# A change to a kernel

A Trainium2 kernel in Tile. Each change is traced through the code before it is run; then its result is given, and at the end why.

## The inputs

From the reference program:

~~~python
D_MODEL = 1024
BATCH = 1
SEQ = 128
DEPTH = 2
DEC_BATCH = 1
DEC_SEQ = 1024
PAST_LEN = 256
F32 = jnp.float32
GRID_W = 64
N_HEADS = 8
N_KV = 2
HEAD_DIM = 64
Q_GROUP = N_HEADS // N_KV
ATT_WIDTH = N_HEADS * HEAD_DIM
KV_WIDTH = N_KV * HEAD_DIM
ROPE_AXIS_DIM = HEAD_DIM // 2
ROPE_THETA = 10000.0
Q_BLOCK = 128
SC_WIDTH = D_MODEL - ATT_WIDTH
CONV_WIDTH = 3
C_HEADS = 8
C_DK = D_MODEL // C_HEADS
C_DV = D_MODEL // C_HEADS
C_WIDTH = C_HEADS * C_DK
CHUNK = 32
D_FF = 2816
N_ATTN_LAYERS = (DEPTH + 1) // 2
N_REC_LAYERS = DEPTH // 2
EVEN_IN_WIDTH = ATT_WIDTH + 2 * KV_WIDTH + 3 * SC_WIDTH
EVEN_SPLITS = (ATT_WIDTH, ATT_WIDTH + KV_WIDTH, ATT_WIDTH + 2 * KV_WIDTH,
               ATT_WIDTH + 2 * KV_WIDTH + SC_WIDTH, ATT_WIDTH + 2 * KV_WIDTH + 2 * SC_WIDTH)
ALPHA = (2 * DEPTH) ** 0.25
BETA = (8 * DEPTH) ** -0.25
EPS = 1e-6
kernel_name = 'hybrid_diffusion_prefix_trunk_step'
_drawn_inputs = setup_inputs
def setup_inputs(seed: int = 0) -> dict:
    key = jax.random.key(seed)
    ks = jax.random.split(key, 25)
    def nrm(idx, shape, scale):
        return jax.random.normal(ks[idx], shape, F32) * scale
    d_in = D_MODEL ** -0.5
    return {
        'x_prompt': nrm(0, (BATCH, SEQ, D_MODEL), 1.0),
        'x_sample': nrm(1, (DEC_BATCH, DEC_SEQ, D_MODEL), 1.0),
        'cache_k': nrm(2, (DEC_BATCH, N_ATTN_LAYERS, PAST_LEN, N_KV, HEAD_DIM), 1.0),
        'cache_v': nrm(3, (DEC_BATCH, N_ATTN_LAYERS, PAST_LEN, N_KV, HEAD_DIM), 1.0),
        'state_hgrn': nrm(4, (DEC_BATCH, N_REC_LAYERS, 2, C_HEADS, C_DK, C_DV), 0.5),
        'c': nrm(5, (DEC_BATCH, D_MODEL), 1.0),
        'c_ctx': nrm(6, (D_MODEL,), 1.0),
        'w_mod': nrm(7, (DEPTH, D_MODEL, 6 * D_MODEL), 0.5 * d_in),
        'b_mod': nrm(8, (DEPTH, 6 * D_MODEL), 0.02),
        'ln1_g': 1.0 + nrm(9, (DEPTH, D_MODEL), 0.02),
        'ln1_b': nrm(10, (DEPTH, D_MODEL), 0.02),
        'ln2_g': 1.0 + nrm(11, (DEPTH, D_MODEL), 0.02),
        'ln2_b': nrm(12, (DEPTH, D_MODEL), 0.02),
        'attn_w_in': nrm(13, (N_ATTN_LAYERS, D_MODEL, EVEN_IN_WIDTH), d_in),
        'attn_q_gain': 1.0 + nrm(14, (N_ATTN_LAYERS, HEAD_DIM), 0.02),
        'attn_k_gain': 1.0 + nrm(15, (N_ATTN_LAYERS, HEAD_DIM), 0.02),
        'sconv_w': nrm(16, (N_ATTN_LAYERS, CONV_WIDTH, SC_WIDTH), CONV_WIDTH ** -0.5),
        'attn_w_out': nrm(17, (N_ATTN_LAYERS, ATT_WIDTH + SC_WIDTH, D_MODEL), (ATT_WIDTH + SC_WIDTH) ** -0.5 * BETA),
        'hgrn_w_in': nrm(18, (N_REC_LAYERS, D_MODEL, 5 * C_WIDTH), d_in),
        'hgrn_lb_logits': nrm(19, (DEPTH, 2, C_WIDTH), 0.5),
        'hgrn_norm_g': 1.0 + nrm(20, (N_REC_LAYERS, C_DV), 0.02),
        'hgrn_w_out': nrm(21, (N_REC_LAYERS, C_WIDTH, D_MODEL), C_WIDTH ** -0.5 * BETA),
        'ffn_w_up': nrm(22, (DEPTH, D_MODEL, 2 * D_FF), d_in),
        'ffn_conv_w': nrm(23, (DEPTH, CONV_WIDTH, 2 * D_FF), CONV_WIDTH ** -0.5),
        'ffn_w_down': nrm(24, (DEPTH, D_FF, D_MODEL), D_FF ** -0.5 * BETA),
    }
def setup_inputs(seed=0):
    import zlib
    import numpy as np
    out = dict(_drawn_inputs(seed))
    spreads = {}
    factors = {'cache_k': 8.0,
     'cache_v': 8.0,
     'state_hgrn': 8.0,
     'attn_q_gain': 8.0,
     'attn_k_gain': 9.023,
     'hgrn_norm_g': 48.764}
    for name, (base, spread) in spreads.items():
        noise = np.random.default_rng([zlib.crc32(name.encode()), seed]).standard_normal(out[name].shape)
        drawn = base * np.exp(spread * noise) if base else spread * noise
        out[name] = jnp.asarray(drawn.astype(out[name].dtype))
    for name, factor in factors.items():
        out[name] = (out[name] * factor).astype(out[name].dtype)
    return out
~~~

## The kernel

This version passes the check below. Parts that the changes do not touch are left out, as marked.

~~~python
from contextlib import ExitStack
import numpy as np
import concourse.bass as bass
import concourse.tile as tile
from concourse import mybir
from concourse.masks import make_identity
F32 = mybir.dt.float32
F32R = mybir.dt.float32r
U8 = mybir.dt.uint8
I32 = mybir.dt.int32
AF = mybir.ActivationFunctionType
ALU = mybir.AluOpType
ET = mybir.EngineType
# ... lines 14 to 16 left out
D = 1024
KT = 8
NT = 9
NTOK = 1152
# ... lines 21 to 25 left out
GRID_W = 64
HD = 64
PW = 1160
IW = 388
OW = 386
SW = 3 * OW
DCH = [(0, 384), (384, 384), (768, 386)]
DEV = [
    [(0, 0, 0, 128), (1, 129, 128, 255)],
    [(1, 384, 383, 384)],
    [(1, 768, 767, 385)],
]
GSEG = [
    [(0, 0, 1, 128), (1, 128, 130, 256)],
    [(1, 384, 386, 384)],
    [(1, 768, 770, 384)],
]
FGROUPS = [[0, 1], [2, 3, 4, 5], [6, 7, 8, 9], [10, 11, 12, 13], [14, 15, 16, 17], [18, 19, 20, 21]]
def r32(ap):
    return ap.bitcast(F32)
def oidx(t):
    return 0 if t == 0 else 129 + 128 * (t - 1)
def hsegs(c, padded):
# ... lines 49 to 54 stand in the diff
    def __init__(self, halves):
        self.halves = halves
    def ks(self, k, kk, c0, n):
        return self.halves[k // 4][:, k % 4:k % 4 + kk, c0:c0 + n]
    def k(self, k, c0, n):
        return self.halves[k // 4][:, k % 4, c0:c0 + n]
def build(tc, ins, outs, consts):
    nc = tc.nc
    ctx = ExitStack()
    mm = nc.tensor.matmul
    cst = ctx.enter_context(tc.tile_pool(name="cst", reuse_waits="tile", bufs=1))
    wp = ctx.enter_context(tc.tile_pool(name="wp", reuse_waits="tile", bufs=1))
    hp = ctx.enter_context(tc.tile_pool(name="hp", reuse_waits="tile", bufs=1))
    def mm3(ps, l, r, start, stop):
        mm(ps, l[0], r[0], start=start, stop=False)
        mm(ps, l[0], r[1], start=False, stop=False)
        mm(ps, l[1], r[0], start=False, stop=stop)
    def wload(src, a, b):
        n = a * b
        raw = wp.tile([P, 1024], F32, tag="wraw", bufs=2, name="wraw")
        hi = wp.tile([P, 1024], F32R, tag="whi", bufs=3, name="whi")
        lo = wp.tile([P, 1024], F32R, tag="wlo", bufs=3, name="wlo")
        nc.sync.dma_start(raw[:, :n].rearrange("p (a b) -> p a b", b=b), src)
        nc.scalar.activation(hi[:, :n], raw[:, :n], AF.Copy)
# ... lines 79 to 83 left out
    def zero_pads(t, cols=((0, 1), (129, 130), (1154, PW))):
        for a, b in cols:
# ... lines 86 to 101 left out
    def mod_col(l, cond, j, k):
        return mods[:, l, cond, j * KT + k:j * KT + k + 1]
    def mod_chunk(l, f0, psp, tag):
        wm = ins["w_mod"][l].rearrange("(k p) f -> p k f", p=P)
        acc = accp.tile([P, 2, 512], F32, tag="macc", name="macc")
        for kk in range(0, KT, 2):
            raw = accp.tile([P, 1024], F32, tag="mraw", bufs=mbufs, name="mraw")
            nc.sync.dma_start(raw.rearrange("p (a b) -> p a b", b=512), wm[:, kk:kk + 2, f0:f0 + 512])
            for k in (kk, kk + 1):
                r = raw[:, (k - kk) * 512:(k - kk + 1) * 512]
                for cond in range(2):
                    if k == 0:
                        nc.vector.tensor_scalar(acc[:, cond, :], r, sil[:, cond, k:k + 1], None, op0=ALU.mult)
                    else:
                        nc.vector.scalar_tensor_tensor(acc[:, cond, :], r, sil[:, cond, k:k + 1],
                                                       acc[:, cond, :], op0=ALU.mult, op1=ALU.add)
        def finish():
            c0 = f0 // P
            for cond in range(2):
                ps = psp.tile([P, 512], F32, tag=tag, name="mps")
                for f in range(4):
                    nc.tensor.transpose(ps[:, f * P:(f + 1) * P], acc[:, cond, f * P:(f + 1) * P], ident)
                m = mods[:, l, cond, c0:c0 + 4]
# ... lines 125 to 131 left out
    def new_h(padded=True):
        hT = tuple(Halves([hp.tile([P, 4, PW], F32R, tag=f"h{q}{a}", name=f"h{q}{a}") for a in range(2)])
                   for q in range(2))
        if padded:
            for t in hT:
                for half in t.halves:
                    zero_pads(half)
        return hT
    def ln_scales(l, i):
# ... lines 141 to 143 left out
        for cond in range(2):
            o = hgb[:, l, i, cond]
            nc.vector.tensor_scalar(o[:, 1, :], mods[:, m, cond, (j + 1) * KT:(j + 2) * KT], 1.0, None, op0=ALU.add)
            nc.vector.tensor_tensor(o[:, 0, :], o[:, 1, :], g, op=ALU.mult)
            nc.vector.tensor_tensor(o[:, 1, :], o[:, 1, :], b, op=ALU.mult)
            nc.vector.tensor_tensor(o[:, 1, :], o[:, 1, :], mods[:, m, cond, j * KT:(j + 1) * KT], op=ALU.add)
    def ln_group(c, y, l, i, tbank, bank, xn_tile, small, tmp=None, hT=None, segs=None, resid=None, final=None):
        xns = ln_stats(c, y, tbank, xn_tile, small, resid, final)
        if final is None:
            ln_out(c, y, l, i, xns, bank, tmp, hT, segs)
    def ln_stats(c, y, tbank, xn_tile, small, resid=None, final=None):
        xns = []
        for t in range(3 * c, 3 * c + 3):
            xn = xn_tile(t)
            st = small.tile([P, 2, 6], F32, tag="bst", bufs=3, name="bst")
            mv = small.tile([P, 4], F32, tag="bmv", bufs=3, name="bmv")
            rr = resid(t) if resid is not None else None
            srcs = [None, None]
            for hf in range(2):
                ps = tbank()
                for k in range(4):
                    nc.tensor.transpose(ps[:, k * P:(k + 1) * P], y[:, 4 * hf + k, t * P:(t + 1) * P], ident)
                half = xn[:, hf * 512:(hf + 1) * 512]
                if rr is not None:
                    nc.vector.scalar_tensor_tensor(half, rr[:, hf * 512:(hf + 1) * 512], ALPHA, ps,
                                                   op0=ALU.mult, op1=ALU.add)
                    srcs[hf] = half
                else:
                    srcs[hf] = ps
                nc.vector.bn_stats(st[:, hf, :], srcs[hf])
            nc.vector.bn_aggr(mv[:, 0:2], st)
            nc.vector.tensor_scalar(mv[:, 2:3], mv[:, 1:2], EPS, None, op0=ALU.add)
            nc.gpsimd.tensor_tensor(mv[:, 2:3], mv[:, 2:3], mhalf[:, 0:1], op=ALU.pow)
            nc.vector.scalar_tensor_tensor(mv[:, 3:4], mv[:, 0:1], -1.0, mv[:, 2:3],
                                           op0=ALU.mult, op1=ALU.mult)
            if rr is not None:
                srcs = [xn]
            w = D // len(srcs)
            for a, src in enumerate(srcs):
                nc.scalar.activation(xn[:, a * w:(a + 1) * w], src, AF.Identity, bias=mv[:, 3:4], scale=mv[:, 2:3])
            if final is None:
                xns.append(xn)
            else:
                g, b, dst = final
                nc.vector.tensor_tensor(xn, xn, g, op=ALU.mult)
# ... lines 189 to 195 stand in the diff
            t2 = tmp()[:, :768].rearrange("p (a b) -> p a b", b=384)
            for k in (k0, k0 + 1):
                ps = bank()
                for q in range(3):
                    nc.tensor.transpose(ps[:, q * P:(q + 1) * P], xns[q][:, k * P:(k + 1) * P], ident)
# ... lines 201 to 212 stand in the diff
            off = 0
            for cond, h0, n in segs:
                hi = hT[0].ks(k0, 2, h0, n)
                lo = hT[1].ks(k0, 2, h0, n)
                nc.scalar.activation(hi, t2[:, :, off:off + n], AF.Copy)
                nc.gpsimd.tensor_tensor(lo, t2[:, :, off:off + n], r32(hi), op=ALU.subtract)
                off += n
    qk = ExitStack()
    pu = qk.enter_context(tc.tile_pool(name="puA", reuse_waits="tile", bufs=1, space=PSUM))
    w_in = ins["attn_w_in"][0]
    hT = new_h()
    def bank(name):
        return pd.tile([P, 512], F32, tag="d", name=name)
    with ExitStack() as st:
        pd = st.enter_context(tc.tile_pool(name="pdS", reuse_waits="tile", bufs=5, space=PSUM))
        sp = st.enter_context(tc.tile_pool(name="sp", reuse_waits="tile", bufs=1))
        rA = sp.tile([P, P], F32, name="rA")
        rB = sp.tile([P, P], F32, name="rB")
        rC = sp.tile([P, 3, P], F32, name="rC")
        for t in (rA, rB, rC):
# ... lines 233 to 238 left out
        ps = bank("psA")
# ... lines 240 to 248 left out
        def load_x(q):
            cols = slice(q * 256, (q + 1) * 256)
            xq.append(sp.tile([P, NT, 256], F32, tag="xq", bufs=3, name="xq"))
            nc.sync.dma_start(xq[q][:, 1:, :], ins["x_sample"][0].rearrange("(t p) d -> p t d", p=P)[:, :, cols])
            nc.sync.dma_start(xq[q][:, 0, :], ins["x_prompt"][0][:, cols])
        psk = pu.tile([P, 3, 512], F32, tag="u", name="psu")
        wm = ins["w_mod"][0].rearrange("(k p) (j f) -> p k j f", p=P, j=6)
        def modulation(b):
            parts = []
            for a in range(2):
# ... lines 259 to 264 left out
                nc.scalar.activation(hi, r3, AF.Copy)
                nc.vector.tensor_tensor(lo, r3, r32(hi), op=ALU.subtract)
                parts.append((hi, lo))
            psr = bank("psr")
# ... lines 269 to 274 left out
            nc.scalar.activation(row, psr[0:4, 0:256], AF.Copy)
# ... lines 276 to 283 left out
        def modulate(b):
            ht = sp.tile([P, NTOK], F32, tag="ht", bufs=2, name="ht")
            for c in (2, 1, 0):
                ps = bank("psx")
# ... lines 288 to 290 left out
                for cond, y0, h0, n in GSEG[c]:
                    nc.vector.tensor_scalar(ht[:, y0:y0 + n], ps[:, y0 - 384 * c:y0 - 384 * c + n],
                                            s1[:, cond, b:b + 1], mod_col(0, cond, 0, b), op0=ALU.mult, op1=ALU.add)
                    hi = hT[0].k(b, h0, n)
                    nc.scalar.activation(hi, ht[:, y0:y0 + n], AF.Copy)
                    nc.gpsimd.tensor_tensor(hT[1].k(b, h0, n), ht[:, y0:y0 + n], r32(hi), op=ALU.subtract)
            for c in (2, 1, 0):
                a = 1 + c * OW
                mm3(psk[:, c, :OW], (wkey[0][:, b, :], wkey[1][:, b, :]), (hT[0].k(b, a, OW), hT[1].k(b, a, OW)),
# ... lines 300 to 316 left out
        ps = bank("psB")
# ... lines 318 to 320 left out
        ps = bank("psC")
# ... lines 322 to 346 left out
    def feature(pu, col, n_in, col0):
        w = wload(wcols(w_in, col), KT, P)
        ps = pu.tile([P, 3, 512], F32, tag="u", name="psu")
        for c in (2, 1, 0):
            a = col0 + c * OW
            for k in range(KT):
                mm3(ps[:, c, :n_in], (w[0][:, k, :], w[1][:, k, :]),
                    (hT[0].k(k, a, n_in), hT[1].k(k, a, n_in)), k == 0, k == KT - 1)
        return ps
    with ExitStack() as st:
        wk = st.enter_context(tc.tile_pool(name="wk", reuse_waits="tile", bufs=1))
# ... lines 358 to 373 left out
        def put_keys(n, k3):
# ... lines 375 to 386 left out
            nc.scalar.activation(kst[:, :, n * P:(n + 1) * P], pt.rearrange("p (a b) -> p a b", b=P), AF.Copy)
        def put_values(n, nt, v):
            v4 = v.rearrange("p (t h d) -> p t h d", h=2, d=HD)
            for kv in range(2):
                nc.scalar.activation(vst[:, n:n + nt, kv, 0, :], v4[:, :, kv, :], AF.Copy)
# ... lines 392 to 395 left out
        for j in (4, 5, 0, 1, 2, 3):
            ps = psk if j == 4 else feature(pus[(j + 1) % 2], j * P, OW, 1)
            fT = work([P, SW], "fT")
            nc.scalar.activation(fT.rearrange("p (a b) -> p a b", b=OW), ps[:, :, :OW], AF.Copy)
# ... lines 400 to 403 left out
            for c in (2, 1, 0):
# ... lines 405 to 411 left out
                t0, n, off = (1, 2, P) if c == 0 else (3 * c, 3, 0)
                m = n * P
                if j == 5:
                    vv = work([P, 384], "sq")
                    nc.scalar.activation(vv, pt[:, :384], AF.Copy)
# ... lines 417 to 419 left out
                    put_values(t0 - 1, n, vv[:, off:off + m])
# ... lines 421 to 424 left out
                nc.scalar.activation(qn, pt[:, :384], AF.Copy)
# ... lines 426 to 438 left out
                t2 = work([P, 384], "t2")
                nc.vector.tensor_tensor(t1[:, :m], qn[:, off:off + m],
                                        ctab[:, t0 - 1:t0 - 1 + n, :].rearrange("p t d -> p (t d)"), op=ALU.mult)
                x4 = qn[:, off:off + m].rearrange("p (g s d) -> p g s d", s=2, d=16)
                s4 = stab[:, t0 - 1:t0 - 1 + n, :].rearrange("p t d -> p (t d)").rearrange(
                    "p (g s d) -> p g s d", s=2, d=16)
                o4 = t2[:, :m].rearrange("p (g s d) -> p g s d", s=2, d=16)
                for s in range(2):
                    nc.gpsimd.tensor_tensor(o4[:, :, s, :], x4[:, :, 1 - s, :], s4[:, :, s, :], op=ALU.mult)
                if j == 4:
                    nc.vector.tensor_tensor(kn[:, t0:t0 + n, :], t1[:, :m].rearrange("p (t d) -> p t d", d=P),
                                            t2[:, :m].rearrange("p (t d) -> p t d", d=P), op=ALU.add)
                    if c == 0:
                        nc.sync.dma_start(outs[2][0, 0].rearrange("t h d -> t (h d)"), qn[:, 0:P])
                        nc.scalar.activation(kn[:, 0, :], qn[:, 0:P], AF.Copy)
# ... lines 454 to 456 left out
                else:
                    dst = qtok[:, :, j * P:(j + 1) * P]
                    if c == 0:
                        nc.scalar.activation(dst[:, 0, :], qn[:, 0:P], AF.Copy)
                    nc.vector.tensor_tensor(dst[:, t0:t0 + n, :], t1[:, :m].rearrange("p (t d) -> p t d", d=P),
                                            t2[:, :m].rearrange("p (t d) -> p t d", d=P), op=ALU.add)
    sp_ = ap.enter_context(tc.tile_pool(name="scp", reuse_waits="tile", bufs=1))
    sc32 = sp_.tile([P, 4, SW], F32, name="sc32")
    with ExitStack() as st:
        wk = st.enter_context(tc.tile_pool(name="wkc", reuse_waits="tile", bufs=1))
# ... lines 467 to 469 left out
        for j in range(4):
# ... lines 471 to 473 left out
            nc.scalar.activation(cg, ps[:, :, :IW], AF.Copy)
# ... lines 475 to 479 left out
            yv = wk.tile([P, 3, OW], F32, tag="cg", bufs=2, name="yv")
            nc.scalar.activation(yv, pr[:, :, 1:1 + OW], AF.Copy, scale=cw[1])
            nc.vector.scalar_tensor_tensor(yv, pr[:, :, 0:OW], cw[0], yv, op0=ALU.mult, op1=ALU.add)
            nc.vector.scalar_tensor_tensor(yv, pr[:, :, 2:2 + OW], cw[2], yv, op0=ALU.mult, op1=ALU.add)
            mod_finish()
            if j < 2:
                mod_chunk(*mod_todo.pop(0), pd, "d")
            ps = feature(pu, 768 + j * P, OW, 1)
            nc.vector.tensor_tensor(sc32[:, j, :].rearrange("p (a b) -> p a b", b=OW), ps[:, :, :OW], yv,
                                    op=ALU.mult)
        mod_finish()
    rhsa = [hp.tile([P, 4, PW], F32R, tag=f"h{q}0", name=f"ra{q}") for q in range(2)]
    pmem = [hp.tile([P, 4 * PW], F32, tag=f"h{q}1", name=f"pm{q}") for q in range(2)]
    with ExitStack() as st:
        at = st.enter_context(tc.tile_pool(name="at", reuse_waits="tile", bufs=1))
        pB = st.enter_context(tc.tile_pool(name="pB", reuse_waits="tile", bufs=8, space=PSUM))
        def bank(name):
            return pB.tile([P, 512], F32, tag="b", name=name)
        for t in rhsa:
            zero_pads(t, ((128, 129), (1153, SW)))
        I2 = at.tile([P, HD], F32, name="I2")
        nc.vector.tensor_tensor(I2, ident[:, 0:HD], ident[:, HD:P], op=ALU.add)
        pslot = [pmem[q][:, a * 1280:(a + 1) * 1280] for a in range(3) for q in range(2)]
        pslot += [at.tile([P, 1280], F32, name=f"pslot{a}") for a in range(2)]
        turn = {"p": 0, "kt": 0}
        groups = [(t, kv) for t in (8, 7, 6, 5, 4, 3, 0, 2, 1) for kv in range(2)]
        pieces = [(g, n) for g, (t, kv) in enumerate(groups) for n in range(10 if t else 1)]
        steps = pieces
        LEAD = 15
        qsts, rss, atts, Pss, pos, PTs, pts = {}, {}, {}, {}, {}, {}, {}
        exps, later = [], {}
        def at_step(i, f):
            later.setdefault(i, []).append(f)
        def prep_q(t, i):
            qs = wp.tile([P, 1024], F32, tag="wraw", bufs=2, name="qs").rearrange(
                "p (h a d) -> p h a d", a=2, d=HD)
            qr = at.tile([P, 512], F32R, tag="qr", bufs=1, name="qr")
            nc.gpsimd.tensor_scalar(qr, qtok[:, t, :], -0.125, 0.0, op0=ALU.mult, op1=ALU.add)
            q3 = qtok[:, t, :].rearrange("p (h d) -> p h d", d=HD)
            r3 = r32(qr).rearrange("p (h d) -> p h d", d=HD)
            nc.gpsimd.tensor_scalar(qs[:, :, 0, :], r3, 1.0, 0.0, op0=ALU.mult, op1=ALU.add)
            nc.gpsimd.tensor_scalar(qs[:, :, 1, :], q3, -0.125, 0.0, op0=ALU.mult, op1=ALU.add)
            nc.gpsimd.tensor_tensor(qs[:, :, 1, :], qs[:, :, 1, :], r3, op=ALU.subtract)
            qf = qs.rearrange("p h a d -> p (h a d)")
            qsts[t] = at.tile([P, 8, P], F32R, tag="qst", bufs=2, name="qst")
            def half(a):
                pt = bank("ppq")
                for h in range(4):
                    nc.tensor.transpose(pt[:, h * P:(h + 1) * P], qf[:, (4 * a + h) * P:(4 * a + h + 1) * P], ident)
                nc.scalar.activation(qsts[t][:, 4 * a:4 * a + 4, :], pt.rearrange("p (a b) -> p a b", b=P), AF.Copy)
            at_step(i + 2, lambda: half(0))
            at_step(i + 3, lambda: half(1))
            rss[t] = at.tile([P, 8, 3], F32, tag="rs", bufs=4, name="rs")
            atts[t] = at.tile([P, 512], F32, tag="att", bufs=1, name="att")
        def part(ps, h, kv, k0, n):
            for v in range(2):
                mm(ps, h, kst[:, 2 * kv + v, k0:k0 + n], start=v == 0, stop=v == 1)
        def piece(g, n):
            t, kv = groups[g]
            qst, rs, h0 = qsts[t], rss[t], 4 * kv
            S = bank("S")
            if n == 0:
                if t == 0:
                    pp = at.tile([P, 512], F32, tag="pp", bufs=2, name="pp")
                    Pss[g] = [pp[:, hh * P:(hh + 1) * P] for hh in range(4)]
# ... lines 545 to 547 left out
            if t == 0:
                for hh in range(4):
                    part(S[:, hh * P:(hh + 1) * P], qst[:, h0 + hh, :], kv, 1280, P)
                mx = at.tile([P, 4], F32, tag="mx0", bufs=2, name="mx0")
                def after():
                    nc.vector.tensor_reduce(mx, S.rearrange("p (a b) -> p a b", b=P), axis=AX.X, op=ALU.min)
                    def ex():
                        for hh in range(4):
                            nc.scalar.activation(Pss[g][hh], S[:, hh * P:(hh + 1) * P], AF.Exp, bias=mx[:, hh:hh + 1],
                                                 scale=-1.0, accum_out=rs[:, h0 + hh, 0:1])
# ... lines 558 to 565 left out
            ha = 2 * pair
            if m == 2:
                for b in range(2):
                    part(S[:, 256 * b:256 * b + 256], qst[:, h0 + ha + b, :], kv, 1024, 256)
            else:
                part(S, qst[:, h0 + ha + m // 3, :], kv, 512 * (m % 3 % 2) if m < 2 else 512 * (m - 3), 512)
            def after():
# ... lines 573 to 580 left out
                hh = ha + b
                nc.vector.scalar_tensor_tensor(mx[:, 6 + b:7 + b], mx[:, 2 * b:2 * b + 1], mx[:, 2 * b + 1:2 * b + 2],
                                               mx[:, 4 + b:5 + b], op0=ALU.min, op1=ALU.min)
                Pt = Pss[g][hh]
                def ex(S_, c0, n_, d0, col):
                    nc.scalar.activation(Pt[:, d0:d0 + n_], S_[:, c0:c0 + n_], AF.Exp, bias=mx[:, 6 + b:7 + b],
                                         scale=-1.0, accum_out=rs[:, h0 + hh, col:col + 1])
# ... lines 588 to 590 left out
        def flip(i):
            g, kt = steps[i]
            pt = bank("ppp")
            for hh in range(4):
                nc.tensor.transpose(pt[:, hh * P:(hh + 1) * P], Pss[g][hh][:, kt * P:(kt + 1) * P], ident)
            pts[i] = pt
        def high(i):
# ... lines 598 to 601 left out
            if i % 5 == 5 - 1:
                p32 = wp.tile([P, 1024], F32, tag="wraw", bufs=2, name="p32")[:, :512]
                nc.scalar.activation(p32, pts.pop(i), AF.Copy)
                nc.gpsimd.tensor_scalar(PT[:, 0, :], p32, 1.0, 0.0, op0=ALU.mult, op1=ALU.add)
                nc.gpsimd.tensor_tensor(PT[:, 1, :], p32, r32(PT[:, 0, :]), op=ALU.subtract)
            else:
                nc.scalar.activation(PT[:, 0, :], pts[i], AF.Copy)
# ... lines 609 to 612 left out
        def values(i, now):
# ... lines 614 to 616 left out
            if kt == 0:
                pos[g] = bank("po")
# ... lines 619 to 624 left out
        def finish(g, i):
# ... lines 626 to 630 left out
            def f0():
                nc.scalar.activation(osb, pos.pop(g), AF.Copy)
                if t:
                    nc.vector.tensor_reduce(rv, rs, axis=AX.X, op=ALU.add)
                    nc.vector.reciprocal(rv, rv)
                else:
                    nc.vector.reciprocal(rv.unsqueeze(2), rs[:, :, 0:1])
            def f1():
                pt = box["f"] = bank("ppf")
                for hh in range(4):
                    mm(pt[:, hh * HD:(hh + 1) * HD], osb[:, hh * P:(hh + 1) * P], I2, start=True, stop=True)
            def f2():
                nc.vector.tensor_tensor(atts[t][:, kv * 256:(kv + 1) * 256].rearrange("p (h d) -> p h d", d=HD),
                                        box["f"][:, 0:256].rearrange("p (h d) -> p h d", d=HD),
                                        rv.unsqueeze(2).to_broadcast([P, 4, HD]), op=ALU.mult)
            def f3():
                pt = box["a"] = bank("ppa")
                for a in range(4):
                    nc.tensor.transpose(pt[:, a * P:(a + 1) * P], atts[t][:, a * P:(a + 1) * P], ident)
            def f4():
                o = oidx(t)
                p3 = box["a"].rearrange("p (a b) -> p a b", b=P)
                nc.scalar.activation(rhsa[0][:, :, o:o + P], p3, AF.Copy)
# ... lines 654 to 662 stand in the diff
                for q in ([0] if i == -LEAD - 3 else [p + 4] if i > -LEAD - 3 else []):
                    if 0 <= q < total and pieces[q][1] == 0 and groups[pieces[q][0]][1] == 0:
                        prep_q(groups[pieces[q][0]][0], i - 1 if q else i - 2)
                if 0 <= i < total:
                    flip(i)
                if exps:
                    exps.pop(0)()
                if 0 <= i - 1 < total:
                    low(i - 1)
                if 0 <= i - PVL < total:
                    values(i - PVL, i)
                if 0 <= i < total:
                    high(i)
                for f in later.pop(i, []):
                    f()
                if after:
                    after()
                after = piece(*pieces[p]) if 0 <= p < total else None
        rhsb = [hp.tile([P, 4, PW], F32R, tag=f"h{q}1", name=f"rb{q}") for q in range(2)]
        for a, b in ((768, SW), (384, 768), (0, 384)):
            for j in range(4):
                hi = rhsb[0][:, j, a:b]
                nc.scalar.activation(hi, sc32[:, j, a:b], AF.Copy)
# ... lines 686 to 691 left out
    with ExitStack() as st:
        wk = st.enter_context(tc.tile_pool(name="wk3", reuse_waits="tile", bufs=1))
# ... lines 694 to 697 left out
        hT = rhsA
        def resid(t):
            xx = wk.tile([P, D], F32, tag="xx", bufs=3, name="xr")
# ... lines 701 to 704 left out
        for c in (2, 1, 0):
# ... lines 706 to 709 left out
            for d in range(KT):
# ... lines 711 to 715 left out
                for cond, a, y0, m in DEV[c]:
                    nc.scalar.activation(y[:, d, y0:y0 + m], ps[:, a - o0:a - o0 + m], AF.Copy,
                                         scale=mod_col(0, cond, 2, d))
            if c == 0:
                for t in hT:
                    for half in t.halves:
                        zero_pads(half)
            def bank():
# ... lines 724 to 726 left out
            ln_group(c, y, 0, 0, lambda: pt_.tile([P, 512], F32, tag="t", name="psl"), bank, lambda t: wk.tile([P, D], F32, tag="xn", bufs=6, name="xn"), wk,
                     lambda: wk.tile([P, 768], F32, tag="ht", bufs=3, name="ht"), hT, hsegs(c, True), resid)
    def ffn(l, hT, mod_list, tail):
        with ExitStack() as st:
            fp = st.enter_context(tc.tile_pool(name=f"fp{l}", reuse_waits="tile", bufs=1))
# ... lines 732 to 740 left out
            def up(col, parts=WHOLE):
# ... lines 742 to 744 left out
                for c in (2, 1, 0):
                    a = c * 384
                    for k in range(KT):
                        mm3(ps[:, c, :IW], (w[0][:, k, :], w[1][:, k, :]),
                            (hT[0].k(k, a, IW), hT[1].k(k, a, IW)), k == 0, k == KT - 1)
# ... lines 750 to 752 left out
                for q in parts:
                    nc.scalar.activation(t3[:, q, :], ps[:, q, 1:1 + OW], AF.Copy, scale=cw[1])
# ... lines 755 to 759 left out
            def down(c, d, wt, G, dd, s):
# ... lines 761 to 765 left out
                for cond, a, y0, m in DEV[c]:
                    nc.vector.scalar_tensor_tensor(y[:, d, y0:y0 + m], ps[:, a - o0:a - o0 + m],
                                                   mod_col(l, cond, 5, d), y[:, d, y0:y0 + m],
# ... lines 769 to 774 left out
            for gi, grp in enumerate(FGROUPS):
                s = []
                for f in grp:
# ... lines 778 to 781 left out
                    for q in parts:
                        nc.vector.tensor_tensor(a[:, q], a[:, q], g[:, q], op=ALU.mult)
                        nc.scalar.activation(hi[:, q], a[:, q], AF.Copy)
# ... lines 785 to 804 left out
                else:
                    su.close()
                    pl = st.enter_context(tc.tile_pool(name=f"plF{l}", reuse_waits="tile", bufs=6 if l else 4, space=PSUM))
                    def bank():
                        return pl.tile([P, 512], F32, tag="l", name="psl")
                    for c in (2, 1, 0):
# ... lines 811 to 814 left out
                        if c < 2:
                            tail(c + 1, fp, bank, cvt)
                    if l:
                        tail(0, fp, bank, cvt)
    def tail0(c, fp, bank, cvt):
        if c == 2:
            ln_scales(0, 1)
            state["h"] = new_h(False)
            state["n"] = 0
        def tmp():
            state["n"] += 1
            if state["n"] % 2:
                return fp.tile([P, 1024], F32, tag="mraw", bufs=1, name="ht")
            return fp.tile([P, 2, 512], F32, tag="macc", name="ht").rearrange("p a b -> p (a b)")
        ln_group(c, y, 0, 1, bank, bank, lambda t: cvt("xn")[:, :D], fp, tmp, state["h"], hsegs(c, False))
    state = {}
    ffn(0, hT, mod_todo + [(1, f0) for f0 in range(0, 6144, 512)], tail0)
    hT = state["h"]
    with ExitStack() as st:
        gp = st.enter_context(tc.tile_pool(name="gp", reuse_waits="tile", bufs=1))
# ... lines 835 to 849 left out
        def chunk_steps(w, evac, c):
            ps = pp.tile([P, 512], F32, tag="p", name="psp")
            a = c * 384
            for k in range(KT):
                mm3(ps[:, :384], (w[0][:, k, :], w[1][:, k, :]),
                    (hT[0].k(k, a, 384), hT[1].k(k, a, 384)), k == 0, k == KT - 1)
# ... lines 856 to 865 left out
        def wtile(name):
            return gp.tile([P, 384], F32, tag="w", bufs=8, name=name)
# ... lines 868 to 872 left out
        def colsof(c):
            return slice(c * 384, (c + 1) * 384)
        def t3(ap):
            return ap.rearrange("p (a b) -> p a b", b=P)
        class Head:
# ... lines 878 to 891 left out
            def ev_q(self, c, ps):
                self.q[c] = wtile("q")
                nc.scalar.activation(self.q[c], ps, AF.Copy)
            def ev_i(self, c, ps):
                if c == 2:
                    self.V = gp.tile([P, NT, P], F32, tag="V", name="V")
                iT = wtile("iT")
                nc.scalar.activation(iT, ps, AF.Copy)
                def later():
# ... lines 901 to 903 left out
                    nc.scalar.activation(self.V[:, 3 * c:3 * c + 3, :].rearrange("p a b -> p (a b)"),
                                         pt[:, :384], AF.Copy)
# ... lines 906 to 917 left out
            def arrays(self, c):
                X, fb, q, cols = self.X, self.fb, self.q.pop(c), colsof(c)
                nc.vector.tensor_scalar(X[:, KBF, cols], fb[:, 0, cols], -1.0, 1.0, op0=ALU.mult, op1=ALU.add)
                nc.vector.tensor_scalar(X[:, KBB, cols], fb[:, 1, cols], -1.0, 1.0, op0=ALU.mult, op1=ALU.add)
                nc.gpsimd.tensor_tensor(X[:, QAF, cols], q, fb[:, 0, cols], op=ALU.mult)
                nc.vector.tensor_tensor(X[:, QAB, cols], q, fb[:, 1, cols], op=ALU.mult)
                kk = wtile("kk")
                nc.vector.tensor_tensor(kk, X[:, KBF, cols], X[:, KBB, cols], op=ALU.add)
# ... lines 926 to 929 left out
                nc.scalar.activation(self.sT[:, 3 * c:3 * c + 3, :].rearrange("p a b -> p (a b)"), ps[:, :384], AF.Copy)
            def level(self, lv, c):
                X, cols = self.X, colsof(c)
                hh = 1 << lv
                nb = 192 // hh
                ps = pst()
                km = wtile("km")
                for half, a, eng in ((0, KBF, nc.scalar.copy), (1, KBB, nc.vector.tensor_copy)):
                    eng(km.rearrange("p (n s r) -> p n s r", s=2, r=hh)[:, :, half, :],
                        X[:, a, cols].rearrange("p (n s r) -> p n s r", s=2, r=hh)[:, :, half, :])
                for q3 in range(3):
                    c0 = c * 384 + q3 * P
                    mm(ps[:, q3 * P:(q3 + 1) * P], km[:, q3 * P:(q3 + 1) * P], scan_ap(X, QAB, QAF, c0, hh),
                       start=True, stop=True)
                t4 = self.tots[c].rearrange("p a (n s) -> p a n s", s=2)
                for half, arrs in ((0, slice(0, 2)), (1, slice(2, 4))):
                    x = X[:, arrs, cols].rearrange("p a (n s r) -> p a n s r", s=2, r=hh)[:, :, :, half, :]
                    eng = nc.vector if half else nc.gpsimd
                    eng.tensor_tensor(x, x, t4[:, :, :, 1 - half].unsqueeze(3).to_broadcast([P, 2, nb, hh]),
# ... lines 949 to 961 left out
            def flip(self, dr, c):
# ... lines 963 to 967 left out
                kb = wtile("kb")
                nc.scalar.activation(kb, pt[:, :384], AF.Copy)
                return kb
            def states(self, dr, c, kb):
# ... lines 972 to 975 left out
                for q3 in (range(2, -1, -1) if dr else range(3)):
                    t = 3 * c + q3
                    d = pt[:, q3 * P:(q3 + 1) * P]
                    if t == 0:
                        ns = gp.tile([P, P], F32, tag="ns", bufs=2, name="ns")
                        nc.scalar.activation(ns, d, AF.Copy)
# ... lines 982 to 985 left out
            def output(self, c):
                po = pst()
                X = self.X
                for q3 in range(3):
                    t = 3 * c + q3
                    cols = slice(t * P, (t + 1) * P)
                    o = po[:, q3 * P:(q3 + 1) * P]
                    mm(o, self.sT[:, t, :], self.V[:, t, :], start=True, stop=t == 0)
                    if t:
                        mm(o, X[:, QAB, cols], self.state_at(1, t), start=False, stop=False)
                        mm(o, X[:, QAF, cols], self.state_at(0, t), start=False, stop=True)
                sq = wtile("sq")
                ss = gp.tile([P, 4], F32, tag="ss", bufs=2, name="ss")
                nc.scalar.activation(sq, po[:, :384], AF.Square)
                nc.vector.tensor_reduce(ss[:, :3], t3(sq), axis=AX.X, op=ALU.add)
                nc.vector.tensor_scalar(ss[:, :3], ss[:, :3], 1.0 / P, EPS, op0=ALU.mult, op1=ALU.add)
                nc.gpsimd.tensor_tensor(ss[:, :3], ss[:, :3], mhalf[:, 0:3], op=ALU.pow)
                self.on = wtile("on")
                nc.vector.tensor_tensor(t3(self.on), t3(po[:, :384]),
                                        ss[:, :3].unsqueeze(2).to_broadcast([P, 3, P]), op=ALU.mult)
                return self.on
            def gated(self, c, on):
                oT = pmt()
                for q3 in range(3):
                    nc.tensor.transpose(oT[:, q3 * P:(q3 + 1) * P], on[:, q3 * P:(q3 + 1) * P], ident)
                og = wtile("og")
                nc.vector.scalar_tensor_tensor(og, oT[:, :384], ng, self.sg[:, colsof(c)], op0=ALU.mult, op1=ALU.mult)
                hi = gp.tile([P, 384], F32R, tag="w", bufs=8, name="ohi")
                lo = gp.tile([P, 384], F32R, tag="w", bufs=8, name="olo")
                nc.scalar.activation(hi, og, AF.Copy)
                nc.vector.tensor_tensor(lo, og, r32(hi), op=ALU.subtract)
                self.oh[c] = (hi, lo)
            def project(self, c):
                wo, oh = self.wo, self.oh.pop(c)
                def step(d):
# ... lines 1021 to 1026 stand in the diff
                                                       op0=ALU.mult, op1=ALU.add)
                return [(seq.index(self.h), lambda d=d: step(d)) for d in range(KT)]
        soon = []
        heads = [Head(h) for h in range(8)]
        def pi(h):
            return (1024 + h * P, heads[h].ev_i)
        def pg(h):
            return (2048 + h * P, heads[h].ev_g)
        def pq(h):
            return (h * P, heads[h].ev_q)
        def pf(h, dr):
            return (3072 + dr * 1024 + h * P, heads[h].ev_f(dr))
        seq = [pg(0)]
        for h in range(8):
            if h:
                seq += [pi(h), pg(h)]
            if h < 7:
                seq += [pf(h + 1, 0), pf(h + 1, 1), pq(h + 1)]
            seq.append(h)
        at = {"n": 0, "loaded": 0, "turn": 0, "last": 0}
        wts, ops = {}, []
        def ahead(n):
            while at["loaded"] < min(n, len(seq)):
                e = seq[at["loaded"]]
                if isinstance(e, int):
                    heads[e].wo = wload(w_out[e * P:(e + 1) * P, :].unsqueeze(1), 1, D)
# ... lines 1053 to 1068 left out
        def fill(n):
            for _ in range(n):
                at["turn"] += 1
                if ops and at["turn"] % 3 == 0:
                    ops.pop(0)[1]()
                elif at["n"] <= at["last"]:
                    next(todo, None)
                elif ops:
                    ops.pop(0)[1]()
# ... lines 1078 to 1080 left out
                next(todo, None)
        def settle():
            while soon:
                soon.pop(0)()
        w0 = [(load(col), ev) for col, ev in (pq(0), pi(0), pf(0, 0))]
        xs = gp.tile([P, 4, NTOK], F32, tag="X", name="X")
        hts = [gp.tile([P, NTOK], F32, tag=tag, name=tag)[:, :768] for tag in ("sT", "sg")]
        def bank(n):
            ring["b"] += 1
            if ring["b"] % 2 == n:
                return pm.tile([P, 512], F32, tag="m", name="psl")
            return (psc.tile([P, 512], F32, tag="s", name="psl") if n < 2 else
                    pout.tile([P, 512], F32, tag="o", name="psl"))
        def tmp():
            ring["h"] += 1
            return hts[ring["h"] % 2]
        ring = {"b": 0, "h": 0}
        x0 = None
        for n, (c, a) in enumerate((c, a) for c in (2, 1, 0) for a in range(3)):
            if n == FIRST[0]:
# ... lines 1101 to 1107 stand in the diff
        heads[0].begin()
        for c in (2, 1, 0):
            chunk(w, heads[0].ev_f(1), c)
        with tc.manual_schedule(engines={ET.PE}):
            for h in range(8):
                hd = heads[h]
                if h:
                    hd.begin()
                at["last"] = seq.index(pq(h + 1) if h < 7 else pg(7))
                for c in (2, 1, 0):
                    fill(FILL["arrays"])
                    hd.arrays(c)
                if h:
                    ops += heads[h - 1].project(0)
                for lv in range(7):
                    for c in (2, 1, 0):
                        hd.level(lv, c)
                        fill(FILL["level"])
                if h:
                    upto(pi(h))
                settle()
                k02 = hd.flip(0, 0), hd.flip(1, 2)
                fill(FILL["state"])
                k11 = hd.flip(0, 1), hd.flip(1, 1)
                fill(FILL["state"])
                hd.states(0, 0, k02[0])
                hd.states(1, 2, k02[1])
                fill(FILL["state"])
                k20 = hd.flip(0, 2), hd.flip(1, 0)
                fill(FILL["state"])
                hd.states(0, 1, k11[0])
                hd.states(1, 1, k11[1])
                fill(FILL["state"])
                hd.states(0, 2, k20[0])
                hd.states(1, 0, k20[1])
                upto(pg(h))
                if h == 7:
                    upto(7)
                    while ops:
                        ops.pop(0)[1]()
                    break
                o2 = hd.output(2)
                fill(FILL["out"])
                o1 = hd.output(1)
                fill(FILL["out"])
                hd.gated(2, o2)
                ahead(seq.index(h) + 1)
                fill(FILL["out"])
# ... lines 1156 to 1158 left out
                fill(FILL["out"])
                ops += hd.project(1)
                fill(FILL["out"])
                hd.gated(0, o0)
                while ops or at["n"] <= at["last"]:
                    if ops:
                        ops.pop(0)[1]()
                    for _ in range(2):
                        if at["n"] <= at["last"]:
                            next(todo, None)
        gs_.close()
        wk = st.enter_context(tc.tile_pool(name="wk4", reuse_waits="tile", bufs=1))
        state["h"] = new_h()
        ln_scales(1, 0)
        turn = {"t": 0, "b": 0, "x": 0, "ht": 0}
        xs, hts = [], []
        def ring(key, tiles):
            turn[key] += 1
            return tiles[turn[key] % len(tiles)]()
        def stats(c):
            def xn(t):
                turn["x"] += 1
                if 3 < turn["x"] < 8:
                    return xs[0][:, turn["x"] - 4, :D]
                return wk.tile([P, D], F32, tag="xn", bufs=3, name="xn")
# ... lines 1184 to 1190 stand in the diff
            return pm.tile([P, 512], F32, tag="m", name="psl")
        def psc_bank():
            return psc.tile([P, 512], F32, tag="s", name="psl")
        def pout_bank():
            return pout.tile([P, 512], F32, tag="o", name="psl")
        def run(steps):
            for _, f in steps:
                f()
        o2 = hd.output(2)
        o1 = hd.output(1)
        hd.gated(2, o2)
        o0 = hd.output(0)
        p2 = hd.project(2)
        run(p2)
        hd.gated(1, o1)
        run(hd.project(1))
        hd.gated(0, o0)
        xs.append(gp.tile([P, 4, NTOK], F32, tag="X", name="X"))
        for tag in ("V", "sT"):
            t = gp.tile([P, NT, P], F32, tag=tag, name=tag).rearrange("p a b -> p (a b)")[:, :768]
            hts.append(lambda t=t: t)
        hts.append(lambda: wk.tile([P, 768], F32, tag="ht", bufs=1, name="ht"))
# ... lines 1213 to 1219 left out
    def tail1(c, fp, bank, cvt):
        if c == 2:
            for n, name in enumerate(("ln2_g", "ln2_b")):
                state[n] = fp.tile([P, D], F32, name=f"fin{n}")
                nc.sync.dma_start(state[n], ins[name][1].partition_broadcast(P))
        def dst(t):
            return outs[0][0] if t == 0 else outs[1][0, (t - 1) * P:t * P, :]
        ln_group(c, y, 1, 1, bank, bank, lambda t: cvt("xn")[:, :D], fp, final=(state[0], state[1], dst))
    ffn(1, state["h"], [], tail1)
# ... lines 1229 to 1250 left out
def kernel(**inputs):
# ... lines 1252 to 1254 left out
    arrays, ins, outs, consts = {}, {}, [], {}
    for name in _INS:
        a = np.ascontiguousarray(inputs[name])
        arrays[f"in_{name}_dram"] = a
        ins[name] = nc.dram_tensor(f"in_{name}_dram", a.shape, mybir.dt.from_np(a.dtype), kind="ExternalInput").ap()
    for name, a in _tables().items():
        arrays[f"const_{name}_dram"] = a
        consts[name] = nc.dram_tensor(f"const_{name}_dram", a.shape, mybir.dt.from_np(a.dtype),
                                      kind="ExternalInput").ap()
    for i, (shape, dtype) in enumerate(_OUTS):
        dt = mybir.dt.from_np(np.dtype(dtype))
        outs.append(nc.dram_tensor(f"out_{i}_dram", shape, dt, kind="ExternalOutput").ap())
    with tile.TileContext(nc, schedule_with_timeline_sim=True) as tc:
        build(tc, ins, outs, consts)
    r = _run(nc, [arrays], core_ids=[0])
    return tuple(r.results[0][f"out_{i}_dram"] for i in range(len(_OUTS)))
~~~

## The check

Each version is built for the chip and then run in the instruction-level simulator with its race detector on. The run must end, and the outputs must be finite and agree with the reference within bounds. A version can fail by a data race, a semaphore race, a deadlock, NaN or inf, wrong values, a read of memory that it has not written, or a refusal by the build. The simulator fills memory that was never written with NaN and refuses most reads of bytes that still belong to an earlier tile. Tile gives a tile its slot at its first write; tiles of one tag take their slots in the order in which the code first writes them, while other ready work may be reordered; a deadlock over slots is found when the kernel is built.

## Change 1, to the kernel above

~~~diff
--- before.py
+++ after.py
@@ -49,6 +49,9 @@
     return [(cond, h0 if padded else y0, n) for cond, y0, h0, n in GSEG[c]]
 FILL = {"arrays": 2, "level": 3, "state": 4, "out": 6}
 FIRST = [1, 3]
+YV = ()
+HA = ()
+PA = (1, 4, 7)
 WHOLE = [slice(0, 3)]
 EACH = [slice(2, 3), slice(1, 2), slice(0, 1)]
 class Halves:
@@ -189,7 +192,7 @@
                 nc.gpsimd.tensor_tensor(xn, xn, b, op=ALU.add)
                 nc.sync.dma_start(dst(t), xn)
         return xns
-    def ln_out(c, y, l, i, xns, bank, tmp, hT, segs, share=False):
+    def ln_out(c, y, l, i, xns, bank, tmp, hT, segs, yv=(), ha=()):
         gc = (0 if i == 0 else 32) + l * KT
         bc = gc + 16
         for k0 in range(0, KT, 2):
@@ -201,12 +204,17 @@
                 off = 0
                 for cond, h0, n in segs:
                     o = hgb[:, l, i, cond]
-                    nc.vector.tensor_scalar(t2[:, k - k0, off:off + n], ps[:, off:off + n], o[:, 0, k:k + 1],
-                                            o[:, 1, k:k + 1], op0=ALU.mult, op1=ALU.add)
+                    hh = t2[:, k - k0, off:off + n]
+                    if k in ha:
+                        nc.scalar.activation(hh, ps[:, off:off + n], AF.Identity, bias=o[:, 1, k:k + 1],
+                                             scale=o[:, 0, k:k + 1])
+                    else:
+                        nc.vector.tensor_scalar(hh, ps[:, off:off + n], o[:, 0, k:k + 1], o[:, 1, k:k + 1],
+                                                op0=ALU.mult, op1=ALU.add)
                     off += n
                 yy = y[:, k, c * 384:(c + 1) * 384]
                 yb, yg = colL[:, bc + k:bc + k + 1], colL[:, gc + k:gc + k + 1]
-                if share and k % 2:
+                if k in yv:
                     nc.vector.tensor_scalar(yy, ps[:, 0:384], yg, yb, op0=ALU.mult, op1=ALU.add)
                 else:
                     nc.scalar.activation(yy, ps[:, 0:384], AF.Identity, bias=yb, scale=yg)
@@ -654,9 +662,9 @@
                 nc.vector.tensor_tensor(rhsa[1][:, :, o:o + P], p3, r32(rhsa[0][:, :, o:o + P]), op=ALU.subtract)
             for n, f in enumerate((f0, f1, f2) + ((f3, f4) if kv else ())):
                 at_step(i + n, f)
-        with tc.manual_schedule(engines={ET.PE, ET.Activation, ET.DVE}):
+        with tc.manual_schedule(engines={ET.PE, ET.Activation}):
             after = None
-            PVL = 3
+            PVL = 5
             total = len(steps)
             for i in range(-LEAD - 3, total + 8):
                 p = i + LEAD
@@ -1021,6 +1029,13 @@
                     ps = pout.tile([P, 512], F32, tag="o", name="pso")
                     mm3(ps[:, :384], (wo[0][:, 0, d * P:(d + 1) * P], wo[1][:, 0, d * P:(d + 1) * P]), oh, True, True)
                     segs = [(0, 0, 128), (1, 128, 256)] if c == 0 else [(1, 0, 384)]
+                    if self.h == 7 and d in PA:
+                        pc = wtile("pc")
+                        for cond, a, m in segs:
+                            nc.scalar.activation(pc[:, a:a + m], ps[:, a:a + m], AF.Copy, scale=mod_col(1, cond, 2, d))
+                        yy = y[:, d, c * 384:(c + 1) * 384]
+                        nc.gpsimd.tensor_tensor(yy, yy, pc, op=ALU.add)
+                        return
                     for cond, a, m in segs:
                         yy = y[:, d, c * 384 + a:c * 384 + a + m]
                         nc.vector.scalar_tensor_tensor(yy, ps[:, a:a + m], mod_col(1, cond, 2, d), yy,
@@ -1101,7 +1116,7 @@
                 x0 = ln_stats(0, y, lambda: bank(0), lambda t: xs[:, t, :D], gp)
             if n == FIRST[1]:
                 ln_out(0, y, 0, 1, x0, lambda: pout.tile([P, 512], F32, tag="o", name="psl"), tmp, hT,
-                       hsegs(0, False), True)
+                       hsegs(0, False), (1, 3, 5, 7))
             chunk(*w0[a], c)
         settle()
         w = load(pf(0, 1)[0])
@@ -1184,7 +1199,7 @@
             return ln_stats(c, y, lambda: ring("t", [pp_bank, pm_bank]), xn, wk)
         def out(c, xns):
             ln_out(c, y, 1, 0, xns, lambda: ring("b", [psc_bank, pout_bank] if c else [pout_bank]),
-                   lambda: ring("ht", hts), state["h"], hsegs(c, True), True)
+                   lambda: ring("ht", hts), state["h"], hsegs(c, True), YV, HA)
         def pp_bank():
             return pp.tile([P, 512], F32, tag="p", name="psl")
         def pm_bank():
~~~

### Trace

1. Hunks in order.
 - Constants `YV = ()`, `HA = ()`, `PA = (1, 4, 7)` are added.
 - `ln_out` replaces `share` with tuples `yv`, `ha`. The affine step into `t2` may run on ScalarE from PSUM `ps`, and `yy` goes to VectorE when `k in yv`.
 - The attention block drops `ET.DVE` from `manual_schedule`, and `PVL` goes from 3 to 5. This touches `PTs`, the "b" banks, `later`, `atts` and `rhsa`.
 - `project.step`: for head 7 and d in `PA`, ScalarE copies `ps` with a scale into `pc` (tag "w", 8 buffers), then GpSimd adds `pc` to `y`.
 - The first `ln_out` call gets `(1, 3, 5, 7)`. The second gets `YV, HA`.

2. Does `ln_out` still bind its arguments? The first call passes yv=(1,3,5,7) and leaves `ha=()`, which matches the old `share and k % 2`. The second passes two empty tuples, so every `yy` goes to `nc.scalar.activation(yy, ps[:, 0:384], AF.Identity, bias=yb, scale=yg)`. `ln_group` passes eight positional arguments ending in `segs` and takes the defaults. Identity with [P,1] bias and scale computes scale*in+bias, the same affine as the VectorE form. The new `k in ha` branch is never taken. Nothing here alters a value beyond rounding.

3. `pc` operands: ScalarE reads `ps`, a PSUM tile from `pout`, and writes fp32 `pc` in SBUF. For c=0, `segs` is (0,0,128),(1,128,256), which covers columns 0..383. Otherwise (1,0,384) covers all 384. GpSimd then reads `pc` and `y`, both SBUF, so it meets the Trainium skill's PSUM page, which says GpSimd cannot touch PSUM. The value is y + scale*ps, the same as the VectorE form. `return` leaves `step` after the whole add.

4. Can `pc` block on tag "w"? Head 7's projections run after the manual block. While p2 runs, `on1`, `on0` and the hi/lo pair of c=2 are live: four of eight slots. Each `pc` needs one more and is freed by its own GpSimd add. If slots rotated strictly, the order sq2, on2, sq1, on1, og2, hi2, lo2, sq0, on0, pc, pc, pc would put the third `pc` on `on1`, which is read only in `gated(1)`. Slots come from a free pool, though, and four are free. No cycle appears.

5. VectorE leaves the manual schedule: do its instructions lose a needed order? The reductions, `f2`, and the subtraction in `f4` each read and write named tiles. Those dependencies carry semaphores regardless of queue order. Slot order per tag follows the code. No race follows from this line.

6. PVL and banks. In each step PE issues `flip(i)`, `values(i - 5)`, then the deferred work and a piece. `po` is live for about ten steps, as with PVL=3, but shifted by two. With S tiles, one `po`, two `ppp` and one transient bank, the shift adds no bank. `ppf` and `ppa` move to steps 5 and 7 mod 10, away from `ppq` at 2 and 3. The buffer count of `PT` is in the left-out lines 598 to 601. Five would now be live at `high(i)` where three were, and its verdict cannot be read here.

7. PVL and the end of the loop. Let total = T. The loop is `for i in range(-LEAD - 3, total + 8)`, so the last trip is i = T+7. The last `values` call needs i - 5 = T-1, hence i = T+4, and `now` = T+4.
 - `finish(g, i)` registers work with `for n, f in enumerate((f0, f1, f2) + ((f3, f4) if kv else ())): at_step(i + n, f)`.
 - `at_step` only appends to `later`. The only runner is `for f in later.pop(i, []): f()` in this loop.
 - The last group is (t=1, kv=1), since `groups` runs t over (8,...,2,1) with kv 0 then 1. So n reaches 4.

8. Which i does the left-out body of `values` pass to `finish`? It cannot be the step index T-1: step T-1 was popped long before, so `f0` would never run, even at PVL=3. It must be `now` or later. The earliest slots for the last group are therefore f0 at T+4, f1 at T+5, f2 at T+6, f3 at T+7 and f4 at T+8.

9. Does any trip run T+8? First group: `values(9, ...)` at i=14 puts f0..f2 at 14..16, all run. A middle group ending at step 99 with kv=1 has `now`=104 and f4 at 108, run. Last group: f4 at T+8, while the last trip is T+7. With PVL=3 the same f4 stood at T+6, inside the range. The printed line after the loop is `rhsb = [hp.tile(...)...]`, with no flush of `later` between. The last `f4` is thus never emitted.

10. What did that `f4` write? `o = oidx(t)` with t=1 gives 129. It writes `rhsa[0][:, :, 129:257]` and `rhsa[1][:, :, 129:257]`. The other writers ahead of the output projection are f4 for other t (t=0: 0..127; t=2: 257..384) and `zero_pads(t, ((128, 129), (1153, SW)))`. Nothing else printed writes columns 129..256 before the c=0 projection reads them.

11. Who reads them? `rhsa` holds the attention half of the output projection's operand (`hT = rhsA` follows), and the c=0 chunk is (0, 384), which includes 129..256. `DEV[0]` has (1, 129, 128, 255), so these columns feed `y` for tokens 128 onward. The bytes sit in tag h00/h10 slots held before by `new_h` tiles; this tile never wrote them.

12. Weighing: `ln_out`, `pc` and the VectorE release close. The `PT` depth is unseen. The dropped last `f4` follows from printed lines on every schedule. The expected first failure is the output projection's matmul at c=0 reading 128 columns of `rhsa` that were never written and that still hold the earlier tile's data.

Verdict before the run: it reads memory that it has not written, or goes out of bounds (chance of passing: 4 in 100).

### Result

The version read memory that it had not written, or went out of bounds.

~~~text
RuntimeError: Attempt to read data for sbuf tensor ra0_2901 (id: 307) accessed memory that's potentially conflicting with
  - h00_85 (line 136, 
~~~

## Trying a fix

Steps 7 to 10 found this fault. `ra0_2901` in the message is `rhsa[0]`, named `ra0`; the unwritten bytes are likely the columns 129 to 256 of the dropped last `f4`. The owner `h00_85` is the earlier tile on tag h00; the message is cut after "(line 136, ". A repair needs trip T+8.

~~~diff
--- before.py
+++ after.py
@@ -667,5 +667,5 @@
             PVL = 5
             total = len(steps)
-            for i in range(-LEAD - 3, total + 8):
+            for i in range(-LEAD - 3, total + PVL + 4):
                 p = i + LEAD
                 for q in ([0] if i == -LEAD - 3 else [p + 4] if i > -LEAD - 3 else []):
~~~

The last trip becomes total + 8, where the last `f4` stands if `finish` gets `now`, so columns 129 to 256 of both `rhsa` tiles are written before the projection. The added trip runs only deferred work: every other call is bounded by `total`. The left-out depth of `PT` and the release of VectorE from the manual schedule remain risks, but the build already got past slot allocation, which weighs for a pass. Chance of passing: 83 in 100.

The patched version passed the check.

The run bears out the missing trip: with T+8 added, the last `f4` is emitted, which cures the fault. The patched version was not run on a chip. It keeps `PVL = 5` and gives up nothing; no other place needs mending in the printed lines. The forecast's "every other call is bounded by `total`" is false for one call: `if exps:` carries no such bound. `after` does, since it is set to `None` once `p` reaches `total`.

## Why change 1 failed

The rule comes from the code: work put in `later` must fall on a trip that the loop still makes. A literal 8 in the bound covered the old lag with one trip to spare, and nothing tied it to `PVL`; the bound now moves with the lag. A chip would be harmed: the tokens of `t` = 1, the last in `groups`, would be projected from stale data of the earlier tile.

The trace in hindsight. The verdict was right, and steps 7 to 10 decided it. Two steps are false in a detail. Step 2 says "`ln_group` passes eight positional arguments ending in `segs`", while the call `ln_out(c, y, l, i, xns, bank, tmp, hT, segs)` passes nine; the finding is untouched. Step 6 puts `ppf` and `ppa` at 5 and 7 mod 10, away from `ppq` at 2 and 3, but the two groups of `t` = 0 have one step each and shift this. `prep_q` for `t` = 2 puts its halves on trips 104 and 105, and the `ppf` of the group that ends at step 99, with `now` = 104, falls on 105 too. No failure over banks followed. Step 8 inferred the index given to `finish`, because the line that passes it is left out; the pass with T+8 as last trip agrees with it. Step 6 left the depth of `PT` open; the patched version passed with `PVL = 5`, so that depth, the released VectorE order and the `pc` path raised no failure in this check.

To carry over. When a software-pipeline lag is raised, recompute the last trip index against the last deferred callback, lag plus its offset, and check that the loop bound still reaches it or something drains the queue.
